# A change to a kernel

A Trainium2 kernel in Tile. Each change is traced through the code before it is run; then its result is given, and at the end why.

## The reference

~~~python
import math
import jax, jax.numpy as jnp
from jax import lax
import numpy as np
D_MODEL = 1024
BATCH = 1
SEQ = 2048
DEPTH = 1
GRID_W = 64
ROPE_THETA = 10000.0
Q_BLOCK = 128
EPS = 1e-6
MLA_HEADS = 8
Q_LORA = 384
KV_LORA = 256
MLA_NOPE = 64
MLA_ROPE = 32
MLA_V = 64
MLA_QK = MLA_NOPE + MLA_ROPE
GQA_HEADS = 8
GQA_KV_HEADS = 2
GQA_HD = 64
IN_SPLITS = (Q_LORA, KV_LORA, MLA_ROPE, GQA_HEADS * GQA_HD, GQA_KV_HEADS * GQA_HD, GQA_KV_HEADS * GQA_HD)
IN_WIDTH = sum(IN_SPLITS)
MLA_OUT = MLA_HEADS * MLA_V
GQA_OUT = GQA_HEADS * GQA_HD
MIX_WIDTH = MLA_OUT + GQA_OUT
D_FF = int(math.ceil((8 * D_MODEL / 3) / 256) * 256)
kernel_name = "hybrid_mla_gqa_axial_encoder_block"
def rmsnorm(x, g):
    xf = x.astype(jnp.float32)
    y = xf * lax.rsqrt(jnp.mean(xf * xf, axis=-1, keepdims=True) + EPS)
    return (y * g.astype(jnp.float32)).astype(x.dtype)
def axial_angles(rows, d_rot):
    d_ax = d_rot // 2
    inv = ROPE_THETA ** (-(jnp.arange(0, d_ax, 2, dtype=jnp.float32) / d_ax))
    row = jnp.repeat(jnp.arange(rows, dtype=jnp.float32), GRID_W)
    col = jnp.tile(jnp.arange(GRID_W, dtype=jnp.float32), rows)
    return row[:, None] * inv[None, :], col[:, None] * inv[None, :]
def rotate(x, ang):
    n = x.shape[-1] // 2
    c = jnp.cos(ang)[:, None, :].astype(x.dtype)
    s = jnp.sin(ang)[:, None, :].astype(x.dtype)
    x1, x2 = x[..., :n], x[..., n:]
    return jnp.concatenate([x1 * c - x2 * s, x1 * s + x2 * c], axis=-1)
def axial_rope(x, ang_r, ang_c):
    d_ax = x.shape[-1] // 2
    return jnp.concatenate([rotate(x[..., :d_ax], ang_r), rotate(x[..., d_ax:], ang_c)], axis=-1)
def blocked_attention(q, k, v, scale):
    B, S, H, D = q.shape
    Hk = k.shape[2]
    G = H // Hk
    Dv = v.shape[-1]
    nb = S // Q_BLOCK
    kf = k.astype(jnp.float32)
    vf = v.astype(jnp.float32)
    qb = q.reshape(B, nb, Q_BLOCK, Hk, G, D).transpose(1, 0, 3, 4, 2, 5)
    def one_block(qblk):
        s = jnp.einsum('bkgqd,bskd->bkgqs', qblk.astype(jnp.float32), kf) * scale
        p = jax.nn.softmax(s, axis=-1)
        return jnp.einsum('bkgqs,bskd->bkgqd', p, vf)
    o = lax.map(one_block, qb)
    o = o.transpose(1, 0, 4, 2, 3, 5).reshape(B, S, H * Dv)
    return o.astype(q.dtype)
def setup_inputs(seed: int = 0) -> dict:
    key = jax.random.key(seed)
    ks = jax.random.split(key, 20)
    L = DEPTH
    def w(k, shape, fan_in):
        return jax.random.normal(k, shape, jnp.float32) * (fan_in ** -0.5)
    def gain(k, n):
        return 1.0 + 0.02 * jax.random.normal(k, (L, n), jnp.float32)
    return {
        "x": jax.random.normal(ks[0], (BATCH, SEQ, D_MODEL), jnp.float32),
        "norm1_g": gain(ks[1], D_MODEL),
        "w_in": w(ks[2], (L, D_MODEL, IN_WIDTH), D_MODEL),
        "q_a_norm_g": gain(ks[3], Q_LORA),
        "w_q_b": w(ks[4], (L, Q_LORA, MLA_HEADS * MLA_QK), Q_LORA),
        "kv_a_norm_g": gain(ks[5], KV_LORA),
        "w_kv_b": w(ks[6], (L, KV_LORA, MLA_HEADS * (MLA_NOPE + MLA_V)), KV_LORA),
        "mla_q_norm_g": gain(ks[7], MLA_QK),
        "mla_k_norm_g": gain(ks[8], MLA_QK),
        "gqa_q_norm_g": gain(ks[9], GQA_HD),
        "gqa_k_norm_g": gain(ks[10], GQA_HD),
        "mla_out_norm_g": gain(ks[11], MLA_OUT),
        "gqa_out_norm_g": gain(ks[12], GQA_OUT),
        "w_o": w(ks[13], (L, MIX_WIDTH, D_MODEL), MIX_WIDTH),
        "norm2_g": gain(ks[14], D_MODEL),
        "w_gate": w(ks[15], (L, D_MODEL, D_FF), D_MODEL),
        "w_up": w(ks[16], (L, D_MODEL, D_FF), D_MODEL),
        "w_down": w(ks[17], (L, D_FF, D_MODEL), D_FF),
    }
def reference(x, norm1_g, w_in, q_a_norm_g, w_q_b, kv_a_norm_g, w_kv_b,
              mla_q_norm_g, mla_k_norm_g, gqa_q_norm_g, gqa_k_norm_g,
              mla_out_norm_g, gqa_out_norm_g, w_o, norm2_g, w_gate, w_up, w_down):
    B, S, _ = x.shape
    rows = S // GRID_W
    ang_r_mla, ang_c_mla = axial_angles(rows, MLA_ROPE)
    ang_r_gqa, ang_c_gqa = axial_angles(rows, GQA_HD)
    offsets = list(np.cumsum(IN_SPLITS)[:-1])
    for l in range(DEPTH):
        h = rmsnorm(x, norm1_g[l])
        p = h @ w_in[l]
        cq, ckv, kpe, gq, gk, gv = jnp.split(p, offsets, axis=-1)
        cq = rmsnorm(cq, q_a_norm_g[l])
        q_a = (cq @ w_q_b[l]).reshape(B, S, MLA_HEADS, MLA_QK)
        ckv = rmsnorm(ckv, kv_a_norm_g[l])
        kv = (ckv @ w_kv_b[l]).reshape(B, S, MLA_HEADS, MLA_NOPE + MLA_V)
        k_nope, v_a = kv[..., :MLA_NOPE], kv[..., MLA_NOPE:]
        k_pe = jnp.broadcast_to(kpe[:, :, None, :], (B, S, MLA_HEADS, MLA_ROPE))
        k_a = jnp.concatenate([k_nope, k_pe], axis=-1)
        q_a = rmsnorm(q_a, mla_q_norm_g[l])
        k_a = rmsnorm(k_a, mla_k_norm_g[l])
        q_a = jnp.concatenate([q_a[..., :MLA_NOPE], axial_rope(q_a[..., MLA_NOPE:], ang_r_mla, ang_c_mla)], axis=-1)
        k_a = jnp.concatenate([k_a[..., :MLA_NOPE], axial_rope(k_a[..., MLA_NOPE:], ang_r_mla, ang_c_mla)], axis=-1)
        o_a = blocked_attention(q_a, k_a, v_a, MLA_QK ** -0.5)
        q_b = rmsnorm(gq.reshape(B, S, GQA_HEADS, GQA_HD), gqa_q_norm_g[l])
        k_b = rmsnorm(gk.reshape(B, S, GQA_KV_HEADS, GQA_HD), gqa_k_norm_g[l])
        v_b = gv.reshape(B, S, GQA_KV_HEADS, GQA_HD)
        q_b = axial_rope(q_b, ang_r_gqa, ang_c_gqa)
        k_b = axial_rope(k_b, ang_r_gqa, ang_c_gqa)
        o_b = blocked_attention(q_b, k_b, v_b, GQA_HD ** -0.5)
        mixed = jnp.concatenate([rmsnorm(o_a, mla_out_norm_g[l]), rmsnorm(o_b, gqa_out_norm_g[l])], axis=-1)
        x = x + mixed @ w_o[l]
        h2 = rmsnorm(x, norm2_g[l])
        x = x + (jax.nn.silu(h2 @ w_gate[l]) * (h2 @ w_up[l])) @ w_down[l]
    return x
_drawn_inputs = setup_inputs
def setup_inputs(seed=0):
    import zlib
    import numpy as np
    out = dict(_drawn_inputs(seed))
    spreads = {}
    factors = {'q_a_norm_g': 5.767,
     'kv_a_norm_g': 2.945,
     'mla_q_norm_g': 5.577,
     'mla_k_norm_g': 4.836,
     'gqa_q_norm_g': 4.744,
     'gqa_k_norm_g': 4.756,
     'mla_out_norm_g': 5.149,
     'gqa_out_norm_g': 5.424,
     'norm2_g': 5.124}
    for name, (base, spread) in spreads.items():
        noise = np.random.default_rng([zlib.crc32(name.encode()), seed]).standard_normal(out[name].shape)
        drawn = base * np.exp(spread * noise) if base else spread * noise
        out[name] = __import__('jax').numpy.asarray(drawn.astype(out[name].dtype))
    for name, factor in factors.items():
        out[name] = (out[name] * factor).astype(out[name].dtype)
    return out
~~~

## The kernel

This version passes the check below. Parts that the changes do not touch are left out, as marked.

~~~python
import math
from contextlib import ExitStack
import numpy as np
import concourse.bass as bass
import concourse.tile as tile
from concourse import mybir
from concourse.masks import make_identity
from concourse._compat import with_exitstack
F32 = mybir.dt.float32
F32R = mybir.dt.float32r
BF16 = mybir.dt.bfloat16
AF = mybir.ActivationFunctionType
ALU = mybir.AluOpType
AX = mybir.AxisListType
PSUM = bass.MemoryType.PSUM
DRAM = bass.MemoryType.DRAM
P = 128
S = 2048
NT = S // P
D = 1024
KD = D // P
QL, KVL, ROPE, NOPE, QK, VD = 384, 256, 32, 64, 96, 64
H = 8
HD = 64
GKV = 2
FF = 2816
NF = FF // P
NP = NF // 2
EPS = 1e-6
GRID_W = 64
TAB = 2 * HD + 2 * ROPE
VW = 130
CH = 512
NCH = S // CH
def _bc(ap, axis, shape):
    return ap.unsqueeze(axis).to_broadcast(shape)
# ... lines 37 to 44 left out
):
# ... lines 46 to 50 left out
    dram = ctx.enter_context(tc.tile_pool(name="dram", bufs=1, space=DRAM))
    const = ctx.enter_context(tc.tile_pool(name="const", bufs=1))
    d_qh = dram.tile([H, QK, S], F32, name="d_qh")
    d_ql = dram.tile([H, QK, S], F32, name="d_ql")
    d_kh = dram.tile([H, QK, S], F32, name="d_kh")
    d_kl = dram.tile([H, QK, S], F32, name="d_kl")
    d_gqh = dram.tile([H, HD, S], F32, name="d_gqh")
    d_gql = dram.tile([H, HD, S], F32, name="d_gql")
    d_gkh = dram.tile([GKV, HD, S], F32, name="d_gkh")
    d_gkl = dram.tile([GKV, HD, S], F32, name="d_gkl")
    d_v = dram.tile([H + GKV, P, NT, VW], F32, name="d_v")
    d_one = dram.tile([1, S], F32, name="d_one")
    d_x1 = dram.tile([NT, P, D], F32, name="d_x1")
    d_h = dram.tile([NCH, P, KD, CH], F32, name="d_h")
    d_s = dram.tile([2, 7, P, KD // 2, CH], F32, name="d_s")
    d_a = dram.tile([2, 7, NP, P, CH], F32, name="d_a")
    d_w = dram.tile([7, NP, P, CH], F32, name="d_w")
    ident = const.tile([P, P], F32, name="ident")
# ... lines 69 to 71 left out
    BANKS = {"sc": 4, "mx": 2, "px": 1, "py": 1}
    TURN = ["sc", "mx", "px", "sc", "sc", "mx", "sc", "py"]
    turn = [0]
    def pst(tag=None):
        uid[0] += 1
        if "a" in pools:
            return pools["a"].tile([P, CH], F32, tag="pa", name=f"pa_{uid[0]}")
        if tag is None:
            tag = TURN[turn[0] % len(TURN)]
            turn[0] += 1
        return pools["b"].tile([P, CH], F32, tag=tag, name=f"{tag}_{uid[0]}", bufs=BANKS[tag])
    def store(dst, src):
        nc.sync.dma_start(dst, src.bitcast(F32))
    def fetch(dst, src):
        nc.sync.dma_start(dst.bitcast(F32), src)
    NG = 23
    C_QA, C_KVA, C_MO, C_GO, C_N2, C_Q, C_K, C_IN = 0, 3, 5, 9, 13, 21, 22, 23
    grow1 = const.tile([KD, P], F32, name="grow1")
    grow = const.tile([NG, P], F32, name="grow")
    gcol = const.tile([P, NG + KD], F32, name="gcol")
    grq = const.tile([P, ROPE], F32, name="grq")
    grk = const.tile([P, ROPE], F32, name="grk")
    ggq = const.tile([P, HD], F32, name="ggq")
    ggk = const.tile([P, HD], F32, name="ggk")
# ... lines 96 to 99 left out
    def load_gains():
        for g, c, n in ((q_a_norm_g, C_QA, 3), (kv_a_norm_g, C_KVA, 2), (mla_out_norm_g, C_MO, 4),
                        (gqa_out_norm_g, C_GO, 4), (norm2_g, C_N2, 8)):
            nc.sync.dma_start(grow[c:c + n, :], g.rearrange("o (k p) -> (o k) p", p=P))
        nc.sync.dma_start(grow[C_Q:C_Q + 1, 0:NOPE], mla_q_norm_g[:, 0:NOPE])
        nc.sync.dma_start(grow[C_K:C_K + 1, 0:NOPE], mla_k_norm_g[:, 0:NOPE])
        nc.sync.dma_start(grq, mla_q_norm_g[0, NOPE:QK].partition_broadcast(P))
        nc.sync.dma_start(grk, mla_k_norm_g[0, NOPE:QK].partition_broadcast(P))
    small = ctx.enter_context(tc.tile_pool(name="small", bufs=4))
    def rstd(dst, src, n):
        uid[0] += 1
        m = src.shape[-1]
        v = small.tile([P, 16], F32, tag="rv", name=f"rv_{uid[0]}")[:, 0:m]
        t = small.tile([P, 16], F32, tag="rt", name=f"rt_{uid[0]}")[:, 0:m]
        nc.vector.tensor_scalar(out=v, in0=src, scalar1=1.0 / n, scalar2=EPS,
                                op0=ALU.mult, op1=ALU.add)
        nc.scalar.activation(out=t, in_=v, func=AF.Sqrt)
        nc.vector.reciprocal(dst, t)
        nc.vector.tensor_tensor(out=v, in0=v, in1=dst, op=ALU.mult)
        nc.vector.scalar_tensor_tensor(out=t, in0=v, scalar=-0.5, in1=dst, op0=ALU.mult, op1=ALU.mult)
        nc.vector.scalar_tensor_tensor(out=dst, in0=t, scalar=1.5, in1=dst, op0=ALU.add, op1=ALU.mult)
    def split_w(hi, lo, raw, col):
        nc.scalar.activation(out=hi, in_=raw, func=AF.Copy, scale=gcol[:, col:col + 1])
        nc.vector.scalar_tensor_tensor(out=lo, in0=raw, scalar=gcol[:, col:col + 1], in1=hi,
                                       op0=ALU.mult, op1=ALU.subtract)
    def mm3(dst, ah, al, bh, bl, first, last):
        nc.tensor.matmul(dst, ah, bh, start=first, stop=False)
        nc.tensor.matmul(dst, ah, bl, start=False, stop=False)
        nc.tensor.matmul(dst, al, bh, start=False, stop=last)
    def transpose_split(hi, lo, src, n):
        for b0 in range(0, n, 4):
            m = min(4, n - b0)
            tp = pst()
            for j in range(m):
                nc.tensor.transpose(tp[:, j * P:(j + 1) * P], src[:, (b0 + j) * P:(b0 + j + 1) * P], ident)
            hv = hi[:, b0:b0 + m, :].rearrange("p a b -> p (a b)")
            lv = lo[:, b0:b0 + m, :].rearrange("p a b -> p (a b)")
            nc.scalar.copy(hv, tp[:, 0:m * P])
            nc.vector.tensor_tensor(out=lv, in0=tp[:, 0:m * P], in1=hv, op=ALU.subtract)
    a_in, a_rest, a_ps = ExitStack(), ExitStack(), ExitStack()
    awi = a_in.enter_context(tc.tile_pool(name="awi", bufs=1))
    aw = a_rest.enter_context(tc.tile_pool(name="aw", bufs=1, side="right"))
    a1 = a_rest.enter_context(tc.tile_pool(name="a1", bufs=1, side="right"))
    a2 = a_rest.enter_context(tc.tile_pool(name="a2", bufs=2, side="right"))
    pools["a"] = a_ps.enter_context(tc.tile_pool(name="pa", bufs=8, space=PSUM))
    def gain_cols(src, c, n):
        gps = pst()
        nc.tensor.transpose(gps[:, 0:n], src, ident[:n, :n])
        nc.vector.tensor_copy(gcol[:, c:c + n], gps[:, 0:n])
    WIN = 1440
    wih = [awi.tile([P, WIN], F32R, name=f"wih{k}") for k in range(KD)]
    wil = [awi.tile([P, WIN], F32R, name=f"wil{k}") for k in range(KD)]
    wqh = [aw.tile([P, H * QK], F32R, name=f"wqh{k}") for k in range(3)]
    wql = [aw.tile([P, H * QK], F32R, name=f"wql{k}") for k in range(3)]
    wkh = [aw.tile([P, H * P], F32R, name=f"wkh{k}") for k in range(2)]
    wkl = [aw.tile([P, H * P], F32R, name=f"wkl{k}") for k in range(2)]
    slots = (("stg", a2), ("qst0", a1), ("stg", a2), ("qst1", a1), ("kst0", a1), ("kst1", a1))
    slot = [0]
    def load_w(w, k, cuts, hi, lo, col):
        for c0, c1 in cuts:
            tag, pool = slots[slot[0] % len(slots)]
            slot[0] += 1
            raw = pool.tile([P, c1 - c0], F32, tag=tag, name=f"raw_{col}_{k}_{c0}")
            nc.sync.dma_start(raw, w[k * P:(k + 1) * P, c0:c1])
            split_w(hi[:, c0:c1], lo[:, c0:c1], raw, col)
    st = {}
    def a_load(t):
        d = st[t] = {}
        d["x"] = xt = a2.tile([P, D], F32, tag="x", name=f"x_{t}")
        nc.sync.dma_start(xt, x[t * P:(t + 1) * P, :])
    def a_tab(t):
        d = st[t]
        d["tab"] = tab = a2.tile([P, TAB], F32, tag="tab", name=f"tab_{t}")
        nc.sync.dma_start(tab, rope_tab[t * P:(t + 1) * P, :])
    def a_t1(t):
        d = st[t]
        d["ss"] = ss = a2.tile([P, 4], F32, tag="ss", name=f"ss_{t}", bufs=3)
        junk = a1.tile([P, D], F32, tag="junk", name=f"jx_{t}")
        nc.scalar.activation(out=junk, in_=d["x"], func=AF.Square, accum_out=ss[:, 0:1])
        d["xh"] = a1.tile([P, KD, P], F32R, tag="xh", name=f"xh_{t}")
        d["xl"] = a1.tile([P, KD, P], F32R, tag="xl", name=f"xl_{t}")
        transpose_split(d["xh"], d["xl"], d["x"], KD)
    P_GQA = (("pg", 672, 512), ("pv", 1184, 256))
    P_MLA = (("pc", 0, 384), ("pk", 384, 288))
    def a_p(t, chunks):
        d = st[t]
        ss = d["ss"]
        for nm, c0, n in chunks:
# ... lines 188 to 191 left out
            if nm == "pc":
                d["craw"] = craw = a2.tile([P, 672], F32, tag="craw", name=f"craw_{t}")
                nc.vector.tensor_copy(craw[:, 0:384], pt[:, 0:384])
                junk = a1.tile([P, D], F32, tag="junk", name=f"jc_{t}")
                nc.scalar.activation(out=junk[:, 0:QL], in_=pt[:, 0:QL], func=AF.Square,
                                     accum_out=ss[:, 1:2])
            elif nm == "pk":
                nc.vector.tensor_copy(craw[:, 384:672], pt[:, 0:288])
                junk = a1.tile([P, D], F32, tag="junk", name=f"jk_{t}")
# ... lines 201 to 204 left out
    def a_scal1(t):
        d = st[t]
        d["r"] = r = a2.tile([P, 8], F32, tag="r", name=f"r_{t}", bufs=3)
# ... lines 208 to 210 left out
        for nm, g in (("tq", ggq), ("tk", ggk)):
            d[nm] = tg = a2.tile([P, 2 * HD], F32, tag=nm, name=f"{nm}_{t}")
# ... lines 213 to 218 left out
    def a_scal2(t):
        d = st[t]
        ss, r = d["ss"], d["r"]
        nc.vector.tensor_scalar(out=r[:, 2:5], in0=ss[:, 1:4], scalar1=r[:, 1:2], scalar2=None,
                                op0=ALU.mult)
        rstd(r[:, 5:6], r[:, 2:3], QL)
        rstd(r[:, 6:7], r[:, 3:4], KVL)
        nc.vector.tensor_scalar(out=r[:, 5:7], in0=r[:, 5:7], scalar1=r[:, 0:1], scalar2=None,
                                op0=ALU.mult)
        d["r2"] = r2 = a2.tile([P, 2], F32, tag="r2", name=f"r2_{t}", bufs=3)
        nc.vector.tensor_tensor(out=r2, in0=r[:, 5:7], in1=r[:, 5:7], op=ALU.mult)
    def rope(dst, src, cc, sn, nh, dim, nm, eng=None):
        eng = eng or nc.gpsimd
        t1 = a1.tile([P, H, HD], F32, tag="t1", name=f"t1_{nm}")
        t2 = a1.tile([P, H, HD], F32, tag="t2", name=f"t2_{nm}")
# ... lines 234 to 243 left out
    def head_sums(dst, src, nh, dim, nm):
        junk = a1.tile([P, D], F32, tag="junk", name=f"jh_{nm}")
        jv = junk[:, 0:nh * dim].rearrange("p (h d) -> p h d", d=dim)
        nc.scalar.activation(out=jv, in_=src, func=AF.Square)
        nc.vector.tensor_reduce(out=dst, in_=jv, axis=AX.X, op=ALU.add)
    def a_gqa(t, eng=None):
        d = st[t]
        r = d["r"]
        d["gqo"] = gqo = a1.tile([P, H, HD], F32, tag="gqo", name=f"gqo_{t}")
        d["gko"] = gko = a1.tile([P, GKV, HD], F32, tag="gko", name=f"gko_{t}")
        hs = a2.tile([P, H + GKV], F32, tag="hs", name=f"hs_{t}")
# ... lines 255 to 265 left out
        d["vst"] = vst = a2.tile([P, H + GKV, VW], F32R, tag="stg", name=f"vst_{t}")
# ... lines 267 to 273 left out
    def a_t3(t):
        d = st[t]
        d["ch"] = a1.tile([P, 5, P], F32R, tag="ch", name=f"ch_{t}")
        d["cl"] = a1.tile([P, 5, P], F32R, tag="cl", name=f"cl_{t}")
        transpose_split(d["ch"], d["cl"], d["craw"], 5)
    def a_qkv(t):
# ... lines 280 to 282 left out
        d["qo"] = qo = a1.tile([P, H, QK], F32, tag="qo", name=f"qo_{t}")
        d["ko"] = ko = a1.tile([P, H, QK], F32, tag="ko", name=f"ko_{t}")
        hs = a2.tile([P, 2, H], F32, tag="hm", name=f"hm_{t}")
        rn = a2.tile([P, 2, H], F32, tag="rn", name=f"rn_{t}")
        kp = a2.tile([P, 1, ROPE], F32, tag="kp", name=f"kp_{t}")
# ... lines 288 to 336 left out
    def a_t4m(t, which="qk"):
        d = st.pop(t) if which[-1] == "k" else st[t]
        tok = slice(t * P, (t + 1) * P)
        for nm, src, col, dh, dl in (("q", d["qo"], C_Q, d_qh, d_ql), ("k", d["ko"], C_K, d_kh, d_kl)):
            if nm not in which:
                continue
            hi = a1.tile([QK, H, P], F32R, tag=f"{nm}st0", name=f"{nm}sh_{t}")
            lo = a1.tile([QK, H, P], F32R, tag=f"{nm}st1", name=f"{nm}sl_{t}")
# ... lines 345 to 356 left out
    def a_t4g(t):
        d = st[t]
        tok = slice(t * P, (t + 1) * P)
        hi = a1.tile([P, 5, P], F32R, tag="gst0", name=f"gsh_{t}")
        lo = a1.tile([P, 5, P], F32R, tag="gst1", name=f"gsl_{t}")
# ... lines 362 to 388 left out
    one = a1.tile([1, D], F32, tag="junk", name="one")
# ... lines 390 to 422 left out
    op = c_stack.enter_context(tc.tile_pool(name="op", reuse_waits="tile", bufs=2))
    bs = b_stack.enter_context(tc.tile_pool(name="bs", reuse_waits="tile", bufs=2))
    UN = NT // 2
    QHB, QLB = 3, 2
    EXB, PHB, PLB = 3, 5, 6
    AHEAD = 24
    EARLY = 12
    HEADAT = 12
    GQA = dict(
        S=-1.6, E=-0.05, C=0.6, B=1.2, Cq=0.85, Bp=1.9, A=1.4, M=1.7, R=0.65, Sh=1.6, Sc=1.9, px=5.45,
        py=7.45, X=0.6, Y=0.75, Z=0.7, T=3.6, D=1.49,
# ... lines 434 to 436 left out
    MLA = dict(
        S=-1.75, E=-0.05, C=0.7, B=1.4, Cq=0.8, Bp=1.4, A=1.35, M=-4.1, R=0.5, Sh=1.6, Sc=1.2, px=5.9,
        py=7.35, X=1.0, Y=1.1, Z=0.75, T=3.85, D=2.1,
# ... lines 440 to 442 left out
    ORDER = list(range(H, 2 * H)) + list(range(H))
    CHUNKS = len(ORDER) * NCH
    TOTAL = CHUNKS * NT
    WOAT = (TOTAL - 60, TOTAL - 40, TOTAL + 2, TOTAL + 4)
    heads, shared, late, late_v = {}, {}, [], []
    def load_head(n):
# ... lines 449 to 451 left out
        if h < H:
            hd["kh"] = kh = op.tile([QK + 1, S], F32R, tag="op0", name=f"kh_{h}")
            hd["kl"] = kl = op.tile([QK, S], F32R, tag="op1", name=f"kl_{h}")
# ... lines 455 to 457 left out
        else:
# ... lines 459 to 463 left out
            else:
                hd["kk"] = kk = op.tile([P, S], F32R, tag="op0", name=f"kk_{h}")
                hd["k1"] = k1 = op.tile([HD + 1, S], F32R, tag="op1", name=f"k1_{h}")
# ... lines 467 to 477 left out
        if one is not None:
            fetch(one, d_one)
            hd["v"] = v = op.tile([P, NT, VW], F32R, tag="opv", name=f"v_{h}")
# ... lines 481 to 487 left out
    def load_q(u, lo):
# ... lines 489 to 491 left out
        if lo:
            ql = bs.tile([QK, CH], F32R, tag="ql", name=f"ql_{u}", bufs=QLB)
# ... lines 494 to 498 left out
        else:
            qh = bs.tile([P, CH], F32R, tag="qh", name=f"qh_{u}", bufs=QHB)
# ... lines 501 to 508 left out
    def mla(u):
        return heads_mla[u // NCH]
    heads_mla = [h < H for h in ORDER]
    def pace(u):
        return MLA if mla(u) else GQA
    def row_sum(i):
        return i % UN in pace(i // UN)["sums"]
    def block(m):
        u, r = divmod(m, NT)
        return (u, r % 4, r // 4) if u == 0 else (u, r // 4, r % 4)
    def max_mm(m):
        u, qt, kc = block(m)
        hd = heads[u // NCH]
        if m % NT == 0:
            cms[u] = (bs.tile([P, 4, 4], F32, tag="cm", name=f"cm_{u}"),
                      bs.tile([P, 4], F32, tag="cx", name=f"cx_{u}"))
# ... lines 525 to 532 left out
    def max_reduce(m):
        u, qt, kc = block(m)
        cm, cx = cms[u]
        nc.vector.tensor_reduce(out=cm[:, qt, kc:kc + 1], in_=pms.pop(m), axis=AX.X, op=ALU.max)
        if kc == 3:
            nc.vector.tensor_reduce(out=cx[:, qt:qt + 1], in_=cm[:, qt, :], axis=AX.X, op=ALU.max)
    def shift_mm(u):
        pcs[u] = pc = pst("mx")
        nc.tensor.transpose(pc[0:4, 0:P], cms.pop(u)[1], ident)
    def shift_row(u):
        cr = bs.tile([4, P], F32R, tag="cr", name=f"cr_{u}")
        nc.scalar.activation(out=cr, in_=pcs.pop(u)[0:4, 0:P], func=AF.Copy, scale=-1.0)
        dst = qs[u, 0][QK:QK + 1, :] if mla(u) else qs[u, 1][HD:HD + 1, :]
        nc.scalar.dma_start(dst.bitcast(F32).rearrange("o (a b) -> o a b", a=4), cr.bitcast(F32))
# ... lines 547 to 559 left out
    def expo(g):
        i, e = divmod(g, 2)
        out = scs[g]
        if row_sum(i):
            if e == 0:
                exs[i] = bw.tile([P, 2, CH], F32, tag="ex", name=f"ex_{i}", bufs=EXB)
            out = exs[i][:, e]
        nc.scalar.activation(out=out, in_=scs.pop(g) if row_sum(i) else out, func=AF.Exp,
                             scale=(QK if mla(g // NT) else HD) ** -0.5)
    def part(tiles, tag, i, bufs):
        if i not in tiles:
            tiles[i] = bw.tile([P, 2, CH], F32R, tag=tag, name=f"{tag}_{i}", bufs=bufs)
        return tiles[i]
    def high(g):
        i, e = divmod(g, 2)
        nc.scalar.copy(part(phs, "ph", i, PHB)[:, e], scs[g])
    def low(g):
        i, e = divmod(g, 2)
        nc.vector.tensor_tensor(out=part(pls, "pl", i, PLB)[:, e], in0=scs.pop(g), in1=phs[i][:, e],
                                op=ALU.subtract)
    def high_unit(i):
        nc.scalar.copy(part(phs, "ph", i, PHB), exs[i])
    def low_unit(i):
        nc.gpsimd.tensor_tensor(out=part(pls, "pl", i, PLB), in0=exs.pop(i), in1=phs[i], op=ALU.subtract)
    def add(i):
# ... lines 585 to 591 left out
        else:
            acc = bw.tile([P, 2, CH], F32, tag="acc", name=f"acc_{u}")
# ... lines 594 to 598 left out
    def pv_high(g):
        u, kt = divmod(g, NT)
        if kt == 0:
            pxs[u] = pst("px")
        v = heads[u // NCH]["v"]
        nc.tensor.matmul(pxs[u], v[:, kt, 0:P], phs[g // 2][:, g % 2], start=kt == 0, stop=kt == NT - 1)
    def pv_low(g):
        u, kt = divmod(g, NT)
        i, e = divmod(g, 2)
        if kt == 0:
            pys[u] = pst("py")
        v, py = heads[u // NCH]["v"], pys[u][0:VD + 1, :]
        if row_sum(i):
            nc.tensor.matmul(py, tail1, phs[i][:, e], start=False, stop=False)
        nc.tensor.matmul(py, v[:, kt, VD:P + 1], pls[i][:, e], start=kt == 0, stop=kt == NT - 1)
        if e == 1:
            phs.pop(i)
            pls.pop(i)
    def out_copy(u):
        nc.scalar.copy(xs_[u % 2][0:VD, :], pxs[u][VD:P, :])
    def out_x(u):
        xs = xs_[u % 2]
        nc.vector.tensor_tensor(out=xs[0:VD, :], in0=pxs.pop(u)[0:VD, :], in1=xs[0:VD, :], op=ALU.add)
    def out_y(u):
        o65s[u] = o65 = bw.tile([VD + 1, CH], F32, tag="o65", name=f"o65_{u}")
        nc.vector.tensor_tensor(out=o65, in0=pys.pop(u)[0:VD + 1, :], in1=xs_[u % 2], op=ALU.add)
    def out_mm(u):
        o65 = o65s.pop(u)
        acc = accs.pop(u)[0]
        pts[u] = pt = pst("mx")
        pv = pt.rearrange("p (a b) -> p a b", b=P)
        for j in range(4):
            js = slice(j * P, (j + 1) * P)
            nc.tensor.transpose(pv[:, j, 0:VD + 1], o65[:, js], ident[0:VD + 1, 0:VD + 1])
            nc.tensor.matmul(pv[:, j, VD + 2:VD + 3], acc[:, 0, js], ones, start=True, stop=True)
    def out_div(u):
        n, c = divmod(u, NCH)
        col = heads[n]["col"]
        pv = pts.pop(u).rearrange("p (a b) -> p a b", b=P)
        rd = bw.tile([P, 4, 1], F32, tag="rd", name=f"rd_{u}")
        nc.vector.tensor_copy(rd, pv[:, :, VD + 2:VD + 3])
        nc.vector.tensor_tensor(out=rd, in0=pv[:, :, VD:VD + 1], in1=rd, op=ALU.add)
        nc.vector.reciprocal(rd, rd)
        nc.vector.tensor_tensor(out=o_sb[c][:, :, col:col + VD], in0=pv[:, :, 0:VD],
                                in1=rd.to_broadcast([P, 4, VD]), op=ALU.mult)
    wo = []
    raws = {}
    def load_wo(k):
        raws[k] = raw = (bw if k < 4 else cw).tile([P, D], F32, tag="ex" if k < 4 else "raw", name=f"wr_{k}",
                                                   bufs=EXB if k < 4 else 3)
        nc.sync.dma_start(raw, w_o[k * P:(k + 1) * P, :])
    def split_wo(k):
        wt = (op if k < 4 else gp).tile([P, 2, D], F32R, tag=f"op{k % 2}", name=f"wo_{k}")
        wo.append(wt)
        split_w(wt[:, 0], wt[:, 1], raws.pop(k), C_MO + k)
    cst = {}
    def c_mix(t):
        d = cst[t] = {}
        ms = op.tile([P, 2, KD, P], F32R, tag="opv", name=f"ms_{t}")
        d["mh"], d["ml"] = ms[:, 0], ms[:, 1]
        transpose_split(d["mh"], d["ml"], o_sb[t // 4][:, t % 4, :], KD)
# ... lines 660 to 676 left out
    pools["b"] = ctx.enter_context(tc.tile_pool(name="pb", reuse_waits="tile", bufs=1, space=PSUM))
    a_t4m(t)
    a_rest.close()
    os_ = ctx.enter_context(tc.tile_pool(name="os", reuse_waits="tile", bufs=4, side="right"))
    o_sb = [os_.tile([P, 4, D], F32, tag="o", name=f"o_{c}") for c in range(NCH)]
    b0 = b_stack.enter_context(tc.tile_pool(name="b0", reuse_waits="tile", bufs=1))
    bw = b_stack.enter_context(tc.tile_pool(name="bw", reuse_waits="tile", bufs=2))
    ones = b0.tile([P, 1], F32, name="ones")
    nc.gpsimd.memset(ones, 1.0)
    tail1 = b0.tile([P, VD + 1], F32R, name="tail1")
    nc.gpsimd.memset(tail1[:, 0:VD].bitcast(F32), 0.0)
    nc.gpsimd.memset(tail1[:, VD:VD + 1].bitcast(F32), 1.0)
    xs_ = [b0.tile([VD + 1, CH], F32, name=f"xs{i}") for i in range(2)]
# ... lines 690 to 692 left out
    def at(key, fn, *args):
        key = max(key, latest.get(fn, key))
        latest[fn] = key
        ops.append((key, len(ops), fn, args))
        return key
# ... lines 698 to 711 left out
        ky = at(g + q["py"] + q["dy"][kt], pv_low, g)
        if kt == NT - 1:
            at(kx + q["X"], out_copy, u)
            k = at(kx + q["Y"], out_x, u)
            k = at(max(k + 0.01, ky + q["Z"]), out_y, u)
            k = at(k + q["T"], out_mm, u)
            at(k + q["D"], out_div, u)
    for m in range(EARLY, TOTAL):
        u = m // NT
        q = pace(u)
        k = m - AHEAD + q["M"]
        at(k, max_mm, m)
        k = at(k + q["R"], max_reduce, m)
        if m % NT == NT - 1:
            k = at(k + q["Sh"], shift_mm, u)
            at(k + q["Sc"], shift_row, u)
    for n in range(1, len(ORDER)):
        at((n - 1) * NCH * NT + HEADAT if n > 1 else -99, load_head, n)
    for u in range(CHUNKS):
        if u >= QHB - 1:
            at(NT * (u - QHB + 1) + 1.2, load_q, u, 0)
        if u >= QLB - 1:
            at(NT * (u - QLB + 1) + 1.2, load_q, u, 1)
    for k in range(4):
        at(WOAT[k], load_wo, k)
        at(WOAT[k] + 8, split_wo, k)
    ops.sort(key=lambda o: (round(o[0], 4), o[1]))
    engines = mybir.EngineType
    with tc.manual_schedule(engines={engines.PE, engines.Activation, engines.DVE, engines.Pool}):
        for _, _, fn, args in ops:
            fn(*args)
    c_mix(0)
    b_stack.close()
    gp = c_stack.enter_context(tc.tile_pool(name="gp", reuse_waits="tile", bufs=2))
    SEVEN = {
        1: (((0, 1), (3, 1)), ((0, 1), (3, 1)), ((0, 1), (3, 1))),
        2: (((2, 1), (3, 1)), ((0, 1),), ((2, 1), (3, -1))),
        3: (((0, 1),), ((1, 1), (3, -1)), ((1, 1), (3, 1))),
        4: (((3, 1),), ((2, 1), (0, -1)), ((0, 1), (2, 1))),
        5: (((0, 1), (1, 1)), ((3, 1),), ((0, -1), (1, 1))),
        6: (((2, 1), (0, -1)), ((0, 1), (1, 1)), ((3, 1),)),
        7: (((1, 1), (3, -1)), ((2, 1), (3, 1)), ((0, 1),)),
    }
    HK = KD // 2
    ORDER7 = (2, 5, 3, 4, 1, 6, 7)
    SUMS = [i for i in ORDER7 if len(SEVEN[i][1]) == 2]
    def block_sum(eng, out, terms, get):
        eng.tensor_tensor(out=out, in0=get(terms[0][0]), in1=get(terms[1][0]),
                          op=ALU.add if terms[1][1] > 0 else ALU.subtract)
    def split(hi, lo, src):
        nc.scalar.copy(hi, src)
        nc.vector.tensor_tensor(out=lo, in0=src, in1=hi, op=ALU.subtract)
    hraw = {}
    def load_h(T):
        for kh in range(2):
            hraw[T, kh] = hr = os_.tile([P, HK, 2, CH], F32, tag="o", name=f"hr_{T}_{kh}")
            for th in range(2):
                nc.sync.dma_start(hr[:, :, th, :], d_h[2 * T + th, :, kh * HK:(kh + 1) * HK, :])
    def token_sum(T, i, q):
        acc = fw.tile([P, CH], F32, tag="ss", name=f"ss_{T}_{i}_{q}")
        block_sum(nc.gpsimd, acc, SEVEN[i][1], lambda blk: hraw[T, blk // 2][:, q, blk % 2, :])
        nc.sync.dma_start(d_s[T, i - 1, :, q, :], acc)
    fw = ctx.enter_context(tc.tile_pool(name="fw", reuse_waits="tile", bufs=2, side="right"))
    cw = c_stack.enter_context(tc.tile_pool(name="cw", reuse_waits="tile", bufs=2))
    for k in range(4, KD):
        load_wo(k)
        split_wo(k)
    with tc.tile_pool(name="c1", reuse_waits="tile", bufs=1) as c1:
        gn2 = c1.tile([P, D], F32, name="gn2")
        nc.sync.dma_start(gn2, norm2_g[0].partition_broadcast(P))
        def c_stat(t):
            d = cst[t]
            o = o_sb[t // 4][:, t % 4, :]
            d["ss"] = ss = c1.tile([P, 4], F32, tag="css", name=f"css_{t}", bufs=4)
            junk = c1.tile([P, CH], F32, tag="cj", name=f"cj_{t}")
            for g in range(2):
                nc.scalar.activation(out=junk, in_=o[:, g * CH:(g + 1) * CH], func=AF.Square,
                                     accum_out=ss[:, g:g + 1])
            rstd(ss[:, 0:2], ss[:, 0:2], CH)
            d["x1"] = c1.tile([P, D], F32, tag="x1", name=f"x1_{t}", bufs=2)
            nc.sync.dma_start(d["x1"], x[t * P:(t + 1) * P, :])
        def c_proj(t):
            d = cst[t]
            x1, ss = d["x1"], d["ss"]
            for g in range(2):
                for n in range(2):
                    cs = slice(n * CH, (n + 1) * CH)
                    pt = pst()
                    for k in range(4 * g, 4 * g + 4):
                        mm3(pt, d["mh"][:, k, :], d["ml"][:, k, :], wo[k][:, 0, cs], wo[k][:, 1, cs],
                            k == 4 * g, k == 4 * g + 3)
                    nc.vector.scalar_tensor_tensor(out=x1[:, cs], in0=pt, scalar=ss[:, g:g + 1], in1=x1[:, cs],
                                                   op0=ALU.mult, op1=ALU.add)
            nc.sync.dma_start(d_x1[t], x1)
            h2 = o_sb[t // 4][:, t % 4, :]
            nc.scalar.activation(out=h2, in_=x1, func=AF.Square, accum_out=ss[:, 2:3])
            rstd(ss[:, 3:4], ss[:, 2:3], D)
            nc.vector.scalar_tensor_tensor(out=h2, in0=x1, scalar=ss[:, 3:4], in1=gn2,
                                           op0=ALU.mult, op1=ALU.mult)
            d["h2"] = h2
        def c_h2(t):
            d = cst.pop(t)
            hs = fw.tile([P, KD, P], F32, tag="hs", name=f"hs_{t}", bufs=1)
            for b0 in (0, 4):
                tp = pst()
                for j in range(4):
                    nc.tensor.transpose(tp[:, j * P:(j + 1) * P], d["h2"][:, (b0 + j) * P:(b0 + j + 1) * P], ident)
                nc.scalar.copy(hs[:, b0:b0 + 4, :].rearrange("p a b -> p (a b)"), tp)
            b, o = divmod(t * P, CH)
            nc.sync.dma_start(d_h[b, :, :, o:o + P], hs)
        c_stat(0)
        for t in range(NT):
            if t + 1 < NT:
                c_mix(t + 1)
                c_stat(t + 1)
            c_proj(t)
            if t > 0:
                c_h2(t - 1)
            if t == NT // 2:
                load_h(0)
            elif t > NT // 2 and t - NT // 2 - 1 < len(SUMS):
                for q in range(HK):
                    token_sum(0, SUMS[t - NT // 2 - 1], q)
    c_stack.close()
    cp = ctx.enter_context(tc.tile_pool(name="cp", reuse_waits="tile", bufs=12, side="right"))
    with tc.tile_pool(name="gu", reuse_waits="tile", bufs=1) as gu:
        bop, raws, cs = {}, {}, {}
        def tokens_operand(T, i):
            if T == 0:
                if i in ORDER7[5:]:
                    b = os_.tile([P, 2, HK, CH], F32R, tag="o", name=f"b{i}")
                    bop[i] = b[:, 0], b[:, 1]
                else:
                    bop[i] = tuple(gu.tile([P, HK, CH], F32R, name=f"b{i}{e}") for e in "hl")
            hi, lo = bop[i]
            st_ = os_.tile([P, HK, CH], F32, tag="o", name=f"hs_{T}_{i}")
            if i in SUMS:
                nc.sync.dma_start(st_, d_s[T, i - 1])
            else:
                kh, th = divmod(SEVEN[i][1][0][0], 2)
                nc.sync.dma_start(st_, d_h[2 * T + th, :, kh * HK:(kh + 1) * HK, :])
            for q in range(HK):
                split(hi[:, q, :], lo[:, q, :], st_[:, q, :])
        def load_gu(j, nm, T):
            w = w_gate if nm == "g" else w_up
            raws[nm] = raw = fw.tile([P, 2, KD, P], F32, tag="raw", name=f"r{nm}_{T}_{j}")
            for fh in range(2):
                f = j + fh * NP
                nc.sync.dma_start(raw[:, fh], w[:, f * P:(f + 1) * P].rearrange("(k p) c -> p k c", p=P))
        def product(T, j, nm, i):
            raw, terms = raws[nm], SEVEN[i][0]
            def block(blk):
                return raw[:, blk // 2, (blk % 2) * HK:(blk % 2 + 1) * HK, :]
            ah = fw.tile([P, HK, P], F32R, tag="ah", name=f"ah_{nm}{T}_{j}_{i}", bufs=5)
            al = fw.tile([P, HK, P], F32R, tag="al", name=f"al_{nm}{T}_{j}_{i}", bufs=5)
            src = block(terms[0][0])
            if len(terms) == 2:
                src = fw.tile([P, HK, P], F32, tag="as", name=f"as_{nm}{T}_{j}_{i}")
                block_sum(nc.gpsimd if nm == "g" else nc.vector, src, terms, block)
            split(ah, al, src)
            bh, bl = bop[i]
            pt = pst()
            for q in range(HK):
                mm3(pt, ah[:, q, :], al[:, q, :], bh[:, q, :], bl[:, q, :], q == 0, q == HK - 1)
            for blk, sign in SEVEN[i][2]:
                c = cs.get((nm, blk))
                if c is None:
                    cs[nm, blk] = c = cp.tile([P, CH], F32, tag="c", name=f"c{nm}_{T}_{j}_{blk}")
                    nc.scalar.activation(out=c, in_=pt, func=AF.Copy, scale=float(sign))
                else:
                    nc.vector.tensor_tensor(out=c, in0=c, in1=pt, op=ALU.add if sign > 0 else ALU.subtract)
        def finish(T, j):
            act = {}
            for blk in (1, 2, 3, 0):
                g, u = cs.pop(("g", blk)), cs.pop(("u", blk))
                nc.scalar.activation(out=g, in_=g, func=AF.Silu)
                nc.vector.tensor_tensor(out=u, in0=u, in1=g, op=ALU.mult)
                act[(0, 2, 1, 3)[blk]] = u
            for i in (5, 2, 6, 7, 1, 3, 4):
                terms = SEVEN[i][0]
                acc = act[terms[0][0]]
                if len(terms) == 2:
                    acc = cp.tile([P, CH], F32, tag="c", name=f"ga_{T}_{j}_{i}")
                    block_sum(nc.vector, acc, terms, lambda blk: act[blk])
                nc.sync.dma_start(d_a[T, i - 1, j], acc)
        wvs = {}
        def load_wv(k):
            wvs[k] = wv = os_.tile([P, 4, CH], F32, tag="o", name=f"wv_{k}")
            for fh in range(2):
                f = k + fh * NP
                nc.sync.dma_start(wv[:, 2 * fh:2 * fh + 2, :].rearrange("p a b -> p (a b)"), w_down[f * P:(f + 1) * P, :])
        def down_sum(k, i):
            acc = fw.tile([P, CH], F32, tag="ss", name=f"ws_{k}_{i}")
            block_sum(nc.gpsimd, acc, SEVEN[i][1], lambda blk: wvs[k][:, blk, :])
            nc.sync.dma_start(d_w[i - 1, k], acc)
        aside = [(load_h, 1)] + [(token_sum, 1, i, q) for i in SUMS for q in range(HK)] + [(load_wv, 0)]
        for k in range(NP):
            if k + 1 < NP:
                aside.append((load_wv, k + 1))
            aside += [(down_sum, k, i) for i in SUMS]
        for T in range(2):
            for j in range(NP):
                first, last = j == 0, j == NP - 1
                for nm in "gu":
                    load_gu(j, nm, T)
                if first or last:
                    for i in ORDER7:
                        if first and T == 0:
                            tokens_operand(0, i)
                        for nm in "gu":
                            product(T, j, nm, i)
                        if last and T == 0:
                            tokens_operand(1, i)
                        if first and T == 0 and i == ORDER7[0]:
                            c_h2(NT - 1)
                else:
                    for nm in "gu":
                        for i in ORDER7:
                            product(T, j, nm, i)
                            if aside:
                                fn, *args = aside.pop(0)
                                fn(*args)
                if T == 0 or not last:
                    finish(T, j)
    with tc.tile_pool(name="dg", reuse_waits="tile", bufs=6) as dg:
        steps = [(T, i, k) for T in range(2) for i in ORDER7 for k in range(NP)]
        raws = {}
        def load_step(n):
            T, i, k = steps[n]
            raws[n] = rw, rt = [dg.tile([P, CH], F32, tag=f"raw{e}", name=f"r{e}_{T}_{i}_{k}") for e in "wt"]
            if i in SUMS:
                nc.sync.dma_start(rw, d_w[i - 1, k])
            else:
                fh, dh = divmod(SEVEN[i][1][0][0], 2)
                f = k + fh * NP
                nc.sync.dma_start(rw, w_down[f * P:(f + 1) * P, dh * CH:(dh + 1) * CH])
            nc.sync.dma_start(rt, d_a[T, i - 1, k])
        AHEAD_D = 5
        for n in range(AHEAD_D):
            load_step(n)
        finish(1, NP - 1)
        for T in range(2):
            xc = [os_.tile([P, 4, D], F32, tag="o", name=f"xc_{T}_{th}") for th in range(2)]
            for th in range(2):
                for j in range(4):
                    nc.sync.dma_start(xc[th][:, j, :], d_x1[8 * T + 4 * th + j])
            left = {blk: sum(blk == b for i in ORDER7 for b, _ in SEVEN[i][2]) for blk in range(4)}
            for i in ORDER7:
                acc = [pst() for _ in range(4)]
                for k in range(NP):
                    n = steps.index((T, i, k))
                    if n + AHEAD_D < len(steps):
                        load_step(n + AHEAD_D)
                    parts = []
                    for e, raw in zip("wt", raws.pop(n)):
                        hi = dg.tile([P, CH], F32R, tag=f"{e}h", name=f"{e}h_{T}_{i}_{k}")
                        lo = dg.tile([P, CH], F32R, tag=f"{e}l", name=f"{e}l_{T}_{i}_{k}")
                        split(hi, lo, raw)
                        parts += [hi, lo]
                    bh, bl, ah, al = parts
                    for j in range(4):
                        js = slice(j * P, (j + 1) * P)
                        mm3(acc[j], ah[:, js], al[:, js], bh, bl, k == 0, k == NP - 1)
                for blk, sign in SEVEN[i][2]:
                    th, dh = divmod(blk, 2)
                    left[blk] -= 1
                    for j in range(4):
                        cv = xc[th][:, j, dh * CH:(dh + 1) * CH]
                        nc.vector.tensor_tensor(out=cv, in0=cv, in1=acc[j], op=ALU.add if sign > 0 else ALU.subtract)
                        if left[blk] == 0:
                            t = 8 * T + 4 * th + j
                            nc.sync.dma_start(out[t * P:(t + 1) * P, dh * CH:(dh + 1) * CH], cv)
def _rope_table():
    def angles(d_rot):
        d_ax = d_rot // 2
        inv = np.float32(10000.0) ** (-(np.arange(0, d_ax, 2, dtype=np.float32) / np.float32(d_ax)))
        rows = S // GRID_W
        row = np.repeat(np.arange(rows, dtype=np.float32), GRID_W)
        col = np.tile(np.arange(GRID_W, dtype=np.float32), rows)
        return [row[:, None] * inv[None, :], col[:, None] * inv[None, :]]
    parts = []
    for d_rot in (HD, ROPE):
        c, s = [], []
        for ang in angles(d_rot):
            c += [np.cos(ang), np.cos(ang)]
            s += [-np.sin(ang), np.sin(ang)]
        parts += c + s
    return np.ascontiguousarray(np.concatenate(parts, axis=1).astype(np.float32))
_INS = ["x", "norm1_g", "w_in", "q_a_norm_g", "w_q_b", "kv_a_norm_g", "w_kv_b",
        "mla_q_norm_g", "mla_k_norm_g", "gqa_q_norm_g", "gqa_k_norm_g",
        "mla_out_norm_g", "gqa_out_norm_g", "w_o", "norm2_g", "w_gate", "w_up", "w_down"]
_OUTS = [((1, S, D), "float32")]
def kernel(**inputs):
    import concourse.bacc as _bacc
    from concourse.bass_utils import run_bass_kernel_spmd as _run
    nc = _bacc.Bacc("TRN2", target_bir_lowering=False, num_devices=1, dynamic_dma_scratch_size=1024)
    arrays, args = {}, []
    feeds = [(n, np.ascontiguousarray(inputs[n])) for n in _INS] + [("rope_tab", _rope_table())]
    for name, a in feeds:
        arrays[f"in_{name}_dram"] = a
        args.append(nc.dram_tensor(f"in_{name}_dram", a.shape, mybir.dt.from_np(a.dtype), kind="ExternalInput").ap())
    for i, (shape, dtype) in enumerate(_OUTS):
        dt = mybir.dt.from_np(np.dtype(dtype))
        args.append(nc.dram_tensor(f"out_{i}_dram", shape, dt, kind="ExternalOutput").ap())
    with tile.TileContext(nc) as tc:
        hybrid_block_kernel(tc, *args)
    r = _run(nc, [arrays], core_ids=[0])
    return r.results[0]["out_0_dram"]
~~~

## The check

Each version is built for the chip and then run in the instruction-level simulator with its race detector on. The run must end, and the outputs must be finite and agree with the reference within bounds. A version can fail by a data race, a semaphore race, a deadlock, NaN or inf, wrong values, a read of memory that it has not written, or a refusal by the build. The simulator fills memory that was never written with NaN and refuses most reads of bytes that still belong to an earlier tile. Tile gives a tile its slot at its first write; tiles of one tag take their slots in the order in which the code first writes them, while other ready work may be reordered; a deadlock over slots is found when the kernel is built.

## Change 1, to the kernel above

~~~diff
--- before.py
+++ after.py
@@ -928,7 +928,8 @@
                     for nm in "gu":
                         for i in ORDER7:
                             product(T, j, nm, i)
-                            if aside:
+                            turn[0] += 1
+                            if aside and turn[0] % 3 == 0:
                                 fn, *args = aside.pop(0)
                                 fn(*args)
                 if T == 0 or not last:
~~~

### Trace

1. The diff has one hunk, in the `else` branch of the gate/up loop, where j is neither 0 nor NP-1.
 - `turn[0] += 1` is added after each `product`. It touches the counter that `pst()` uses to choose PSUM tags from `TURN`.
 - `if aside:` becomes `if aside and turn[0] % 3 == 0:`. It thins out the calls of `load_h(1)`, `token_sum(1, ..)`, `load_wv`, `down_sum`, which touch tag "o" of `os_`, tag "ss" of `fw`, `d_s[1]` and `d_w`.

2. PSUM tags. In this branch `product` calls `pst()` once (`turn[0] += 1`), and the new line adds another, so the counter moves by 2 per product. Over 8 entries, an even phase takes sc, px, sc, sc and an odd phase mx, sc, mx, py. Can a bank be overcommitted? Each product's tile is read by its own `activation` or `tensor_tensor` and then released; its first matmul has `start=True`, which starts a fresh group in its bank. Later `acc = [pst() for _ in range(4)]` takes four consecutive entries from some phase. Any such window has at most three sc, two mx, one px and one py, within `BANKS`. This closes.

3. How often is the condition met? The counter modulo 3 advances by 2 per product and nothing else calls `pst()` between j=1 and j=9. Exactly one in three consecutive products pops. NP = 22 // 2 = 11, so j = 1..9 gives 9 trips of 14 products: 126 per T, hence 42 pops per T whatever the starting value, and 84 in all.

4. Length of `aside`. `SUMS` keeps those i in ORDER7 whose second entry has two terms: 3, 4, 1, 6, 7 (2 and 5 have one). The list holds 1 `load_h` + 5*4 = 20 `token_sum` + 1 `load_wv(0)` = 22. For k = 0..9 each k adds `load_wv(k+1)` and five sums, 60; k = 10 adds five. The total is 87. Before the change 126 chances in T=0 drained it; now 84 chances exist over both T.

5. Is T=1's token data ready? `tokens_operand(1, i)` runs at T=0, j=10, reading `d_s[1, i-1]`. The first 21 pops are `load_h(1)` and all the `token_sum` calls, reached by about product 63 of T=0. This closes.

6. Slots of tag "o" (bufs=4). `b6` and `b7` hold two through T=1. After 42 pops, 22 + 3*6 = 40 cover k = 0..2, pop 41 is `load_wv(4)` and pop 42 is `down_sum(3, 3)`. So `wv_3` and `wv_4` occupy the other two when `st_` of `tokens_operand(1, 2)` needs one. Does this lock? `wv_3` awaits `down_sum(3, 4)`, (3,1), (3,6), (3,7), which come later in the code, at T=1. These read only `wv_3`, write "ss" tiles and store to `d_w`; none needs `st_` or T=1 operands. They are ready work that may be scheduled ahead on GpSimd and the DMA queue, freeing `wv_3` before `st_`. No cycle follows from the printed lines, though the order now depends on that reordering.

7. What remains undone? Pops 83 and 84 are `down_sum(10, 3)` and `down_sum(10, 4)`: the k = 10 group begins at entry 83 (22 + 60 + 1). Entries 85, 86, 87, `down_sum(10, 1)`, `(10, 6)`, `(10, 7)`, are never executed. No loop after T drains `aside`; the j = 10 branch does not touch it.

8. Who else writes those bytes? `d_w` is written only by `nc.sync.dma_start(d_w[i - 1, k], acc)` in `down_sum`. So `d_w[0, 10]`, `d_w[5, 10]` and `d_w[6, 10]` have no writer among the printed lines. In the last phase `load_step` does, for i in `SUMS`, `nc.sync.dma_start(rw, d_w[i - 1, k])`, with `steps` running k over 0..10. For T=0, i=1, k=10 it reads `d_w[0, 10]`, a block of 128 x 512 never written, and again for i=6 and i=7, and once more at T=1. The simulator fills such memory with NaN. Whether a tool names it at the DMA read or at the NaN, the cause is the missing write.

9. Weighing. The missing three sums are certain on every schedule, by counting 84 against 87. The slot lock of step 6 is only possible and closes if ready work moves ahead. Any NaN is the consequence of the same unwritten read, which comes first. The forecast is a failure by reading DRAM that was never written, at the down projection's i=1, k=10 load.

Verdict before the run: it reads memory that it has not written, or goes out of bounds (chance of passing: 3 in 100).

### Result

The version produced NaN or inf.

~~~text
NonfiniteError: d_w_74 has 65536 nan elements, 100%
~~~

## Trying a fix

Steps 7 and 8 found this fault. The message's `d_w_74` is likely the DRAM tile `d_w`, and 65536 is 128 x 512, one whole block, hence 100%. The repair must run the three `down_sum` calls left in `aside` before `load_step` reads them.

~~~diff
--- before.py
+++ after.py
@@ -935,4 +935,6 @@
                 if T == 0 or not last:
                     finish(T, j)
+        for fn, *args in aside:
+            fn(*args)
     with tc.tile_pool(name="dg", reuse_waits="tile", bufs=6) as dg:
         steps = [(T, i, k) for T in range(2) for i in ORDER7 for k in range(NP)]
~~~

The loop issues entries 85 to 87, so all 87 run and every block that `load_step` reads from `d_w` has a writer earlier in the code. `wv_10` is already loaded and only stays live a little longer in tag "o"; `xc` takes its slot afterwards, and tag "ss" has no other late user. The slot question of step 6 is unchanged, and the failing version was built despite it. A pass is likely; wrong values hidden by the NaN remain a small risk. Chance of passing: 93 in 100.

The patched version passed the check.

The run confirms that no slot deadlock or other fault lay behind the first one, in the simulator only; the patched version was not run on a chip. The patch cures the fault and keeps the change: 84 entries are still popped one product in three. It gives up the interleaving of the last three `down_sum` calls with products, since they now follow the whole loop over `T`.

## Why change 1 failed

Each entry of a list of deferred work must be run before the code that reads its results. That rule comes from the code. The NaN fill comes from the check. Before the change the 126 products of T=0 alone were enough for the 87 entries, so no drain after the loop was needed. A chip (not run) would be harmed too: it would multiply whatever DRAM held, because the sums were never computed.

The trace in hindsight. Steps 3, 4, 7 and 8 decided it: 84 pops against 87 entries, then the sole writer of `d_w`. The verdict's class, a read of memory not written, is not the class the check gave, which is NaN or inf; the fault behind both is the same unwritten data. Step 6 left a slot doubt that leaned on reordering; the failing version got past the build, and the patched version, with the same pops up to that point, passed. Only the two counts per product in steps 2 and 3 lean on left-out lines, those that take "a" out of `pools`; with one count per product, `% 3` would still give 42 pops per T.

To carry over. When a change thins out the calls that drain a list of deferred work, count the remaining calls over all trips against the list's length, and look for what reads the results of the entries left over.
